# A change to a kernel

A Trainium2 kernel in raw Bass. Each change is traced through the code before it is run; then its result is given, and at the end why.

## The inputs

From the reference program:

~~~python
D_MODEL = 1024
BATCH = 1
SEQ = 256
DEPTH = 1
CTX_LEN = 256
GRID_W = 64
D_MIX = D_MODEL
HEAD_DIM = 64
D_POOL = D_MIX // 4
D_RWKV = (D_MIX - D_POOL) // 2
D_HGRN = D_MIX - D_POOL - D_RWKV
POOL_WINDOWS = (2, 4, 8, 16)
N_POOL_GROUPS = len(POOL_WINDOWS)
POOL_GROUP = D_POOL // N_POOL_GROUPS
H_RWKV = D_RWKV // HEAD_DIM
H_HGRN = D_HGRN // HEAD_DIM
LORA_W = 64
LORA_A = 64
N_DIR = 2
HGRN_CHUNK = 32
D_RWKV_IN = 3 * D_RWKV + N_DIR * (LORA_W + LORA_A)
D_IN = D_POOL + D_RWKV_IN + 2 * D_HGRN + N_DIR * D_HGRN + D_MIX
ALPHA = float((2 * DEPTH) ** 0.25)
BETA = float((8 * DEPTH) ** -0.25)
LN_EPS = 1e-5
GN_EPS = 64e-5
RMS_EPS = 1e-6
DEPTH_2 = 2
SB_HEADS = 8
FOX_HEADS = 8
DSA_HEADS = 8
DSA_KV_HEADS = 2
DSA_GROUP = DSA_HEADS // DSA_KV_HEADS
IDX_HEADS = 4
IDX_DIM = 64
BRANCH_WIDTH = SB_HEADS * HEAD_DIM
N_BRANCH = 3
D_FF = 4 * D_MODEL
ROPE_THETA = 500000.0
ROT_DIM = HEAD_DIM // 4
Q_BLOCK = 128
TOPK_MAX = 256
NORM_EPS = 1e-6
COL_TOTAL = sum(COL_SIZES)
def setup_inputs(seed=0):
    out = dict(first_inputs(seed))
    for name, value in second_inputs(seed + 1).items():
        if name != "x":
            out[name + "_2"] = value
    return out
def setup_inputs(seed=0):
    import zlib
    import numpy as np
    out = dict(_drawn_inputs(seed))
    spreads = {}
    factors = {'rwkv_a0': 4.52,
     'rwkv_gn_g': 3.821,
     'rwkv_gn_b': 5.895,
     'hgrn_norm_g': 3.7,
     'g_final_2': 7.443,
     'pool_scale': 3.165}
    for name, (base, spread) in spreads.items():
        noise = np.random.default_rng([zlib.crc32(name.encode()), seed]).standard_normal(out[name].shape)
        drawn = base * np.exp(spread * noise) if base else spread * noise
        out[name] = jnp.asarray(drawn.astype(out[name].dtype))
    for name, factor in factors.items():
        out[name] = (out[name] * factor).astype(out[name].dtype)
    return out
~~~

## The kernel

This version passes the check below. Parts that the changes do not touch are left out, as marked.

~~~python
import collections
from contextlib import ExitStack
import numpy as np
import concourse.bass as bass
from concourse import mybir
F32 = mybir.dt.float32
I32 = mybir.dt.int32
ALU = mybir.AluOpType
ACT = mybir.ActivationFunctionType
AX = mybir.AxisListType.X
P = 128
D = 1024
KT = D // P
T = 256
HALF = 64
MODC = 3 * D
N_RW = 384
JT = N_RW // P
# ... lines 19 to 29 left out
SLOTS = 3
NB = 8
CONST = {}
FIRST_CONST = 3 * P
def constants():
# ... lines 35 to 53 left out
    for g, win in enumerate((2, 4, 8, 16)):
        left, right = win // 2, win - 1 - win // 2
        row, x = np.arange(P) // 64, np.arange(P) % 64
        lo, hi = np.maximum(x - left, 0), np.minimum(x + right, 63)
# ... lines 58 to 75 left out
STACK_A = [("mod_b", 24), ("rwkv_w0", 6), ("rwkv_a0", 6), ("rwkv_k_k", 3), ("rwkv_k_a", 3), ("rwkv_r_k", 6),
           ("rwkv_gn_g", 3), ("rwkv_gn_b", 3), ("hgrn_lb_logits", 6), ("hgrn_norm_g", 3), ("pool_scale", 2),
           ("ln_g", 8), ("ln_b", 8), ("rwkv_shift", 33)]
STACK_B = [("g_mix_2", 16), ("g_mlp_2", 16), ("g_final_2", 8)]
ROWS_A = sum(n for _, n in STACK_A)
ROWS_B = sum(n for _, n in STACK_B)
COL = {}
for _n, (_name, _rows) in enumerate(STACK_A + STACK_B):
# ... lines 84 to 93 stand in the diff
            [(0, 0, 512)], [(0, 512, 512)], [(0, 1024, 512)],
            [(0, 1536, 512)], [(0, 2048, 512)], [(0, 2560, 512)]] + [[(0, 4172 + 512 * n, 512)] for n in range(6)]
N_IN = len(LAYER_IN)
# ... lines 97 to 106 stand in the diff
        self.filled = sem(name + "_filled")
        self.emptied = {"A": sem(name + "_emptied_act"), "D": sem(name + "_emptied_dve")}
        self.at = {g: k for k, (g, _) in enumerate(plan) if g}
        self.n_filled = sum(1 for g, _ in plan if g)
        self.n_emptied = {e: sum(1 for g, x in plan if g and x == e) for e in "AD"}
        assert not loops or len(plan) % banks == 0
    def bank(self, g):
        return self.first + self.at[g] % self.banks
    def _full(self, g):
        return sum(1 for x, _ in self.plan[:self.at[g] + 1] if x)
    def _empty(self, g):
        e = self.plan[self.at[g]][1]
        return e, sum(1 for x, y in self.plan[:self.at[g] + 1] if x and y == e)
    def start(self, eng, which):
        if self.loops:
            sem, n = (self.filled, self.n_filled) if which == "P" else (self.emptied[which], self.n_emptied[which])
            eng.sem_inc(sem, n)
    def wait_filled(self, eng, g, it=0, before=0):
        n = self._full(g) + (0 if before or not self.loops else self.n_filled)
        eng.wait_ge(self.filled, it * self.n_filled + n)
    def wait_emptied(self, eng, g, it=0, before=0):
        e, n = self._empty(g)
        n += 0 if before or not self.loops else self.n_emptied[e]
        eng.wait_ge(self.emptied[e], it * self.n_emptied[e] + n)
    def wait_free(self, pe, g, it=0):
        k, before = self.at[g] - self.banks, 0
        while k < 0 or not self.plan[k][0]:
            if k < 0:
                if not self.loops or before:
                    return
                k, before = k + len(self.plan), 1
            else:
                k -= self.banks
        self.wait_emptied(pe, self.plan[k][0], it, before)
    def wait_all(self, eng):
        for e in "AD":
            if self.n_emptied[e]:
                eng.wait_ge(self.emptied[e], self.n_emptied[e] * (self.loops + 1 if self.loops else 1))
class Pool:
    def __init__(self, sem, name, plan, first, banks):
        self.filled = sem(name + "_filled")
        self.emptied = {"A": sem(name + "_emptied_act"), "D": sem(name + "_emptied_dve")}
        self.first, self.at, self.fill, self.empty, self.before = first, {}, {}, {}, {}
        at, held, met = 0, [None] * banks, {"A": 0, "D": 0}
        for g, e, n in plan:
            at = (at + at % n) % banks
            met[e] += 1
            self.at[g], self.fill[g], self.empty[g] = at, len(self.fill) + 1, (e, met[e])
            self.before[g] = [h for h in held[at:at + n] if h]
            held[at:at + n] = [g] * n
            at = (at + n) % banks
        self.met = met
    def bank(self, g):
        return self.first + self.at[g]
    def wait_filled(self, eng, g):
        eng.wait_ge(self.filled, self.fill[g])
    def wait_emptied(self, eng, g):
        e, n = self.empty[g]
        eng.wait_ge(self.emptied[e], n)
    def wait_free(self, pe, g):
        for e in "AD":
            last = [self.empty[h][1] for h in self.before[g] if self.empty[h][0] == e]
            if last:
                pe.wait_ge(self.emptied[e], max(last))
    def wait_all(self, eng):
# ... lines 172 to 188 stand in the diff
        steps.append((x, met[x] // n, met[x] % n))
# ... lines 190 to 193 left out
def run_streams(**streams):
    for x, _, _ in order_of_streams():
        next(streams[x])
# ... lines 197 to 205 stand in the diff
    "I": [x for l in range(1, 7) for x in ([(f"i{l}{d}", "A", 1) for d in range(2)],
                                           [(f"{y}{l}{d}", "D", 1) for d in range(2) for y in ("xt" if l < 6 else "x")])],
# ... lines 208 to 216 left out
def pool_of(x, j, k):
# ... lines 218 to 221 left out
    return {"T": "tail", "E": "prepare", "Y": "prepare", "N": "hgrn", "Q": "hgrn", "H": "hgrn", "M": "out"}.get(x, "rwkv")
def plan_of(pool):
# ... lines 224 to 233 stand in the diff
def plan_layer():
    p = [("ss1", "A", 1), ("qc0", "A", 1), ("qc1", "A", 1), ("kc", "A", 1), ("qi", "A", 1), ("vc", "A", 1), ("ki", "A", 1), ("wi", "D", 1),
# ... lines 236 to 252 left out
class LayerPool(Pool):
    def wait_filled(self, eng, g, l):
        Pool.wait_filled(self, eng, (g, l))
    def wait_emptied(self, eng, g, l):
        Pool.wait_emptied(self, eng, (g, l))
    def wait_free(self, pe, g, l):
        Pool.wait_free(self, pe, (g, l))
    def bank(self, g, l):
        return Pool.bank(self, (g, l))
# ... lines 262 to 266 left out
def build(nc, a, out, first=True, second=True, dump=None):
    ctx = ExitStack()
    with ctx:
        sems = {}
        def sem(name):
            if name not in sems:
                sems[name] = ctx.enter_context(nc.semaphore(name))
            return sems[name]
        arena = ctx.enter_context(nc.sbuf_tensor("arena", [P, 207 * 256], F32))
        top = [0]
        def take(n, shape=None):
            v = arena[:, top[0]:top[0] + n]
            top[0] += n
            assert top[0] <= 207 * 256, top[0]
            if shape:
                names = "abcd"[:len(shape)]
                v = v.rearrange("p (" + " ".join(names) + ") -> p " + " ".join(names),
                                **{x: s for x, s in zip(names, shape)})
            return v
        psum = ctx.enter_context(nc.psum_tensor("psum", [P, NB, 512], F32))
        ring = take(SLOTS * KT * 512, (SLOTS, KT, 512))
        const = take(N_CONST)
        cols = take(ROWS_A + ROWS_B)
        xr = take(KT * T, (KT, T))
        cos, sin = take(T), take(T)
# ... lines 292 to 298 left out
        def cst(name):
            o, n, of_layers = CONST[name]
            return (const2 if of_layers else const)[:, o:o + n]
# ... lines 302 to 305 left out
        us = take(11 * 512, (11, 512))
# ... lines 307 to 315 left out
        modc = take(48, (24, 2))
        silu_c = take(16, (KT, 2))
# ... lines 318 to 321 left out
        pos_i = take(T).bitcast(I32)
        dmid, nmid, ecol = take(8, (2, 4)), take(8, (2, 4)), take(16, (2, 2, 4))
        share = top[0]
        hq = take(JT * T, (JT, T))
        hi = take(JT * 512, (JT, 512))
        hz = take(6 * 512, (6, 512))
# ... lines 328 to 335 left out
        se = take(2 * T, (2, T))
# ... lines 337 to 346 left out
        cross = iback.rearrange("p (h d t) -> p h d t", h=2, d=2)
# ... lines 348 to 355 stand in the diff
        assert top[0] <= late
# ... lines 357 to 363 stand in the diff
        top[0] = late
        xt = take(KT * 512, (KT, 512))
        pv = take(2 * T, (2, T))
        pooled = take(2 * T, (2, T))
        top[0] = base
        ht = take(KT * T, (KT, T))
        gt = take(24 * T, (24, T))
# ... lines 371 to 400 left out
        assert KT * T + 32 * T <= (2 * KT + 36) * T
# ... lines 402 to 408 stand in the diff
        hg = Pool(sem, "hgrn", plan_of("hgrn"), 6, 2)
        wo = Pool(sem, "mixed_out", [(f"wo{n}", "D", 1) for n in range(4)], 4, 4)
        rd = Banks(sem, "read", PLAN_READ)
        ly = LayerPool(sem, "layer", [((g, l), e, n) for l in range(LAYERS) for g, e, n in plan_layer()], 0, NB)
        en = Banks(sem, "end", PLAN_END)
        s_slot = [sem(f"slot{s}_landed") for s in range(SLOTS)]
        s_used = sem("chunks_used")
        s_const = sem("constants_landed")
        s_tables = sem("tables_landed")
        s_in = sem("inputs_landed")
        s_out = sem("out_landed")
        def bank(b, g, l=None):
            return psum[:, b.bank(g) if l is None else b.bank(g, l), :]
        def two(b, g, n0=0, n1=512, rows=slice(0, P), l=None):
# ... lines 423 to 434 left out
        def ht_flat(k):
            return ht[:, k, :]
# ... lines 437 to 443 stand in the diff
            return dict(xr=xr, ht=ht)
        N_SMALL = len(STACK_A) + len(STACK_B) + 6
        block = ctx.enter_context(nc.Block())
# ... lines 447 to 473 stand in the diff
                else:
                    before, end = divmod(l * LAYER_CHUNKS + i - SLOTS, LAYER_CHUNKS)
                    if CHUNK_ENDS[end]:
                        ly.wait_filled(sp, CHUNK_ENDS[end], before)
                    else:
                        sp.wait_ge(sem("down_read"), 6 * before + (end - 28 - (end > 31)) + 1)
                for dst, src in pieces:
                    sp.dma_start(dst, src).then_inc(s_slot[n % SLOTS], 16)
# ... lines 482 to 562 left out
        def prepare_tensor(pe, j, take_bank, turn):
            for x, w, src in (("w", wup, us[:, 9, :]), ("a", aup, us[:, 10, :])):
                if x == "w" and j == 0:
                    pe.wait_ge(sem("tanh_ready"), 1)
# ... lines 567 to 570 left out
                    yield
# ... lines 572 to 578 stand in the diff
            for d in range(2):
                mm = pe.matmul(b[:, 0:T], cst("blocks"), bt[:, d, :], start=d == 0, stop=d == 1)
# ... lines 581 to 583 left out
        def score_tensor(pe, j, take_bank, turn):
# ... lines 585 to 596 left out
            if j == 0:
                tl.wait_all(pe)
# ... lines 599 to 1014 left out
        def _(pe):
            ident, ones, blocks = cst("ident"), cst("ones"), cst("blocks")
            def used():
                pe.drain().then_inc(s_used, 1)
            def take_bank(b, g, it=None):
                if it is None:
                    b.wait_free(pe, g)
                else:
                    b.wait_free(pe, g, it)
                return bank(b, g, it)
            def turn(dst, src):
                n = src.shape[0]
                return pe.transpose(dst, src, ident[0:n, 0:n])
            def parameter_columns():
                pe.wait_ge(s_in, 16 * N_SMALL)
                for g, st, n in (("colsA", stackA, ROWS_A), ("colsB", stackB, ROWS_B)):
                    turn(take_bank(setup, g)[:, 0:n], st[0:n, :]).then_inc(setup.filled, 1)
            def raw_latent():
                pe.wait_ge(sem("x_landed"), 32)
                for g in range(4):
                    b = take_bank(setup, f"xr{g}")
                    for k in range(2):
                        for m in range(2):
                            o = k * T + m * P
                            mm = turn(b[:, o:o + P], x4[:, 2 + m, (2 * g + k) * P:(2 * g + k + 1) * P])
                    mm.then_inc(setup.filled, 1)
            pe.wait_ge(s_const, 16)
            pe.wait_ge(sem("c_landed"), 32)
# ... lines 1043 to 1088 stand in the diff
                        for t in range(2):
                            for k in range(KT):
# ... lines 1091 to 1097 stand in the diff
                            mm = pe.matmul(b[:, 0:T], xt[:, k, T + m * P:T + (m + 1) * P], w[:, k, 0:T], start=k == 0, stop=k == KT - 1)
# ... lines 1099 to 1110 stand in the diff
                        for gg in range(2):
                            g = 2 * n + gg
                            for m in range(2):
                                mm = pe.matmul(b[gg * HALF:(gg + 1) * HALF, m * P:(m + 1) * P], pv[:, m, g * HALF:(g + 1) * HALF],
# ... lines 1115 to 1122 stand in the diff
                        tl.wait_emptied(pe, f"pool{n}_0")
                        for gg in range(2):
# ... lines 1125 to 1130 stand in the diff
                    yield
                run_streams(T=tail_tensor(), E=turns_of(prepare_tensor, pe, take_bank, turn), S=turns_of(score_tensor, pe, take_bank, turn),
                            L=turns_of(full_tensor, pe, take_bank, turn), I=turns_of(inverse_tensor, pe, take_bank, turn),
                            C=turns_of(chain_tensor, pe, take_bank, turn), Y=turns_of(read_tensor, pe, take_bank, turn),
                            H=turns_of(hgrn_tensor, pe, take_bank, turn), Q=turns_of(hgrn_out_tensor, pe, take_bank, turn),
# ... lines 1136 to 1142 stand in the diff
                                       skip_group_check=True)
# ... lines 1144 to 1158 left out
            else:
                pe.sem_inc(s_used, len(FIRST))
                pe.wait_ge(setup.emptied["D"], 1)
                pe.sem_inc(setup.filled, 4)
# ... lines 1163 to 1260 left out
        def prepare_scalar(act, j, copy, done, emptied):
# ... lines 1262 to 1288 left out
            act.drain()
# ... lines 1290 to 1293 left out
            for d in range(2):
                act.wait_ge(sem("e_cumulated"), 2 * j + d + 1)
                for c in range(4):
                    q = slice(c * P, (c + 1) * P)
                    act.activation(sw[:, d, q], sw[:, d, q], ACT.Exp, scale=-DECAY, bias=dmid[:, d, c:c + 1])
                    if c >= 2:
# ... lines 1300 to 1305 stand in the diff
                done("e_decays")
# ... lines 1307 to 1309 left out
        def score_scalar(act, j, copy, done, emptied):
            if j == 0:
                act.wait_ge(sem("zeroed"), 1)
            def tokens(g, dst):
# ... lines 1314 to 1412 left out
        def _(act):
            def copy(dst, src, scale=1.0):
                return act.activation(dst, src, ACT.Copy, scale=scale)
            def done(name):
                act.drain().then_inc(sem(name), 1)
            def emptied(b, ins):
# ... lines 1419 to 1432 stand in the diff
                done("silu_ready")
# ... lines 1434 to 1489 stand in the diff
                            Y=turns_of(read_scalar, act, copy, done, emptied), H=turns_of(hgrn_scalar, act, copy, done, emptied),
                            Q=turns_of(hgrn_out_scalar, act, copy, done, emptied), N=turns_of(rwkv_out_scalar, act, copy, done, emptied),
                            M=nothing(len(GROUPS["M"])))
                act.activation(rstd_ln[:, 0:1], one_, ACT.Ln)
                for k in range(KT):
                    act.wait_ge(sem("centred"), k + 1)
                    act.activation(sq[:, k, :], xr[:, k, :], ACT.Square).then_inc(sem("ln_squared"), 1)
                rd.wait_filled(act, "lnvar")
                emptied(rd, act.activation(rstd_ln, bank(rd, "lnvar")[:, 0:T], ACT.Ln, bias=eps(LN_EPS), scale=1.0 / D))
                act.drain()
# ... lines 1500 to 1516 left out
        def gained(dve, gain, ready, ks):
            for k in ks:
                dve.tensor_scalar(raw[:, k, :], xr[:, k, :], gain[:, k:k + 1], None, ALU.mult).then_inc(sem(ready), 1)
        def normed(dve, fence, ready):
            dve.reciprocal(rsq, rsq)
# ... lines 1522 to 1535 stand in the diff
            dve.wait_ge(sem("lb_exp"), 1)
# ... lines 1537 to 1541 left out
            fence()
# ... lines 1543 to 1549 stand in the diff
                if t < JT:
# ... lines 1551 to 1560 left out
            for d in range(2):
                o = COL["rwkv_r_k"] + JT * d
                dve.tensor_copy(rc[:, :, 3 + d:4 + d], cols[:, o:o + JT].unsqueeze(2))
            fence()
# ... lines 1565 to 1579 stand in the diff
                        S=turns_of(score_vector, dve, done, emptied, bc, fence), L=turns_of(full_vector, dve, done, emptied, bc, fence),
                        I=turns_of(inverse_vector, dve, done, emptied, bc, fence), C=turns_of(chain_vector, dve, done, emptied, bc, fence),
                        Y=turns_of(read_vector, dve, done, emptied, bc, fence), H=turns_of(hgrn_vector, dve, done, emptied, bc, fence),
# ... lines 1583 to 1585 left out
            for n in range(4):
                wo.wait_filled(dve, f"wo{n}")
                for t in range(2):
                    k = 2 * n + t
                    ins = dve.scalar_tensor_tensor(xr[:, k, :], bank(wo, f"wo{n}")[:, t * T:(t + 1) * T], modc[:, 2 * KT + k, 0:1],
                                                   xr[:, k, :], ALU.mult, ALU.add)
                    ins.then_inc(sem("summed"), 1)
            rd.wait_filled(dve, "lnsum")
            fence()
            for k in range(KT):
                dve.scalar_tensor_tensor(xr[:, k, :], bank(rd, "lnsum")[:, 0:T], -1.0 / D, xr[:, k, :], ALU.mult, ALU.add).then_inc(
                    sem("centred"), 1)
            fence()
            dve.sem_inc(rd.emptied["D"], 1)
            dve.wait_ge(sem("ln_scaled"), 1)
            gain = cols[:, COL["g_mix_2"]:COL["g_mix_2"] + KT]
# ... lines 1602 to 1606 left out
        def prepare_vector(dve, j, done, emptied, bc, fence):
# ... lines 1608 to 1640 left out
            done("e_bonus")
# ... lines 1642 to 1647 stand in the diff
                dve.scalar_tensor_tensor(la[:, d, :], la[:, d, :], -1.0, cl[:, d, :], ALU.mult, ALU.mult)
# ... lines 1649 to 1828 left out
        def layer_vector(dve, l, done, emptied, bc, fence):
# ... lines 1830 to 1926 left out
            for b_ in range(3):
                for n in range(4):
# ... lines 1929 to 1931 left out
                    gate = gt[:, 8 * b_ + 2 * n:8 * b_ + 2 * n + 2, :]
# ... lines 1933 to 1967 left out
        def _(dve):
            def done(name):
                dve.drain().then_inc(sem(name), 1)
            def emptied(b, ins):
                ins.then_inc(b.emptied["D"], 1)
# ... lines 1973 to 1982 left out
            setup.wait_filled(dve, "colsC")
            emptied(setup, dve.tensor_copy(ccol, bank(setup, "colsC")[:, 0:16].rearrange("p (s k) -> p s k", s=2)))
            done("c_columns")
            dve.wait_ge(sem("x_landed"), 32)
# ... lines 1987 to 1993 left out
            for g in range(4):
                setup.wait_filled(dve, f"xr{g}")
                emptied(setup, dve.tensor_copy(xr[:, 2 * g:2 * g + 2, :], bank(setup, f"xr{g}").rearrange("p (a t) -> p a t", a=2)))
            if first:
                dve.wait_ge(sem("std_ready"), 1)
                dve.reciprocal(rstd4, rstd4)
                fence()
# ... lines 2001 to 2029 stand in the diff
            emptied(setup, dve.tensor_copy(cols[:, ROWS_A:], bank(setup, "colsB")[:, 0:ROWS_B]))
# ... lines 2031 to 2033 left out
            else:
                dve.sem_inc(sem("residual_ready"), KT)
# ... lines 2036 to 2071 left out
~~~

## The check

Each version is built for the chip and then run in the instruction-level simulator with its race detector on. The run must end, and the outputs must be finite and agree with the reference within bounds. A version can fail by a data race, a semaphore race, a deadlock, NaN or inf, wrong values, a read of memory that it has not written, or a refusal by the build. The simulator fills memory that was never written with NaN and refuses most reads of bytes that still belong to an earlier tile.

## Change 1, to the kernel above

~~~diff
--- before.py
+++ after.py
@@ -84,10 +84,11 @@
     COL[_name] = sum(n for _, n in (STACK_A + STACK_B)[:_n])
 def rows_of(w, k0, k1, c0, c1):
     return w[k0 * P:k1 * P, c0:c1].rearrange("(k p) n -> p k n", p=P)
-FIRST = ([("mod_w", 512 * n, 512 * n + 512) for n in range(6)]
-         + [("w_in", a, b) for a, b in ((256, 768), (768, 1280), (1280, 1664), (1664, 2176), (2176, 2688),
-                                        (2688, 3200), (0, 256), (3200, 3712), (3712, 4224))]
-         + [("w_out", 0, 512), ("w_out", 512, 1024)])
+FIRST = [("mod_w", 0, 512, 0), ("mod_w", 512, 1024, 1), ("mod_w", 1024, 1536, 2), ("mod_w", 1536, 2048, 0),
+         ("w_in", 256, 768, 1), ("w_in", 768, 1280, 2), ("w_in", 1280, 1664, 0),
+         ("w_in", 1664, 2176, 2), ("w_in", 2176, 2688, 0), ("w_in", 2688, 3200, 2),
+         ("w_in", 0, 256, 0), ("mod_w", 2048, 2560, 2), ("mod_w", 2560, 3072, 0), ("w_in", 3200, 3712, 2), ("w_in", 3712, 4224, 0),
+         ("w_out", 0, 512, 1), ("w_out", 512, 1024, 0)]
 LAYER_IN = [[(0, 3080, 512)],
             [(0, 3592, 64), (64, 3592, 64), (128, 3656, 64), (192, 3656, 64), (256, 3848, 256)],
             [(0, 3720, 128), (128, 4104, 64), (192, 4104, 64), (256, 4168, 4), (260, 3072, 8), (324, 3072, 8)],
@@ -97,10 +98,12 @@
 LAYER_CHUNKS = N_IN + 3 + 2 + 8 + 8
 assert LAYER_CHUNKS % SLOTS == 0
 PIECES = [1] * len(FIRST) + [len(x) for x in LAYER_IN] + [1] * (LAYER_CHUNKS - N_IN)
+SLOT = [x[3] for x in FIRST] + [n % SLOTS for n in range(len(FIRST), len(FIRST) + LAYER_CHUNKS)]
 def landed(n):
-    return 16 * sum(PIECES[m] for m in range(n % SLOTS, n + 1, SLOTS))
+    return 16 * sum(PIECES[m] for m in range(n + 1) if SLOT[m] == SLOT[n])
 SLOT_PER_LAYER = [16 * sum(PIECES[len(FIRST) + i] for i in range(LAYER_CHUNKS) if (len(FIRST) + i) % SLOTS == s)
                   for s in range(SLOTS)]
+USERS_BEFORE = [max([m for m in range(n) if SLOT[m] == SLOT[n]], default=-1) + 1 for n in range(len(FIRST) + SLOTS)]
 class Banks:
     def __init__(self, sem, name, plan, loops=0, first=0, banks=NB):
         self.plan, self.loops, self.first, self.banks = plan, loops, first, banks
@@ -172,17 +175,17 @@
         for e in "AD":
             if self.met[e]:
                 eng.wait_ge(self.emptied[e], self.met[e])
-TAIL = "TETETEETEEHEHTEHEHTHETH"
+TAIL = "TTETETTTTTTTTETETEETEEHTETEHTHTHTETHTEH"
 def order_of_streams():
     turns, steps = list(TAIL), []
     for j in range(JT):
         more = j + 1 < JT
-        turns += list("SSS" + "ILHIHILHIHILHIHL")
+        turns += list("SSS" + "ILHILHILHILH")
         if more:
             n = "N" if j else ""
-            turns += list(f"IEQ{n}IEQ{n}IEQ{n}IEIEQ{n}EQ{n}IEQ{n}" + "CECHCHECHCHECHCHC" + "Y")
+            turns += list("IEHIEH" + f"IEQ{n}IEQ{n}IQ{n}IEQ{n}IEQ{n}IQ{n}" + "CECEHCEHCEHCHCHECHCE" + "Y")
         else:
-            turns += list("IQNIQNIQNIQNQNIQNIM" + "CMCMCMCMCMCMCMCM" + "YMNNMNMNNMMMMN")
+            turns += list("IHIH" + "IQNIQNIQNIQNIQNIQNM" + "CMCMCMCMCMCMCMCM" + "YMNNMNMNNMMMMN")
     met = collections.Counter()
     for x in turns:
         n = len(GROUPS[x])
@@ -197,9 +200,10 @@
     for x in streams.values():
         assert next(x, None) is None
 GROUPS = {
-    "T": [[("pv0", "D", 1), ("pv1", "D", 1)], [("g0", "A", 1)], [("g1", "A", 1)], [("pool0", "A", 1), ("pool1", "A", 1)],
-          [("g2", "A", 1)], [("pmix0", "D", 1), ("pmix1", "D", 1)], [("g3", "A", 1)]],
-    "E": [[("w0", "A", 1), ("w1", "A", 1)], [("a0", "A", 1), ("a1", "A", 1), ("kk", "A", 1)], [], [], [], [], [], [], [("bonus", "D", 1)], []],
+    "T": [[(f"fh{t}", "A", 1)] for t in range(12)]
+         + [[("pv0", "D", 1), ("pv1", "D", 1)], [("gt0", "D", 1)], [("pool0", "A", 1), ("pool1", "A", 1)], [("gt1", "D", 1)],
+            [("g0", "A", 1)], [("g1", "A", 1)], [("pmix0", "D", 1), ("pmix1", "D", 1)], [("g2", "A", 1)], [("g3", "A", 1)]],
+    "E": [[("w0", "A", 1), ("w1", "A", 1)], [("a0", "A", 1), ("a1", "A", 1), ("kk", "A", 1)], [], [], [], [], [], [], [], [], [("bonus", "D", 1)], []],
     "S": [[("vtok", "A", 1)] + [(f"{x}{d}", "A", 1) for d in range(2) for x in ("ktok", "btok")],
           [(f"{x}{d}", e, 2) for d in range(2) for x, e in (("up", "D"), ("low", "A"))], [(f"t0{d}", "A", 1) for d in range(2)]],
     "L": [[(f"lk{d}", "D", 2)] for d in range(2)] + [[(f"akb{d}", "D", 2)] for d in range(2)],
@@ -224,10 +228,9 @@
     return [(f"{g}_{j}", e, n) for x, j, k in order_of_streams() for g, e, n in GROUPS[x][k] if pool_of(x, j, k) == pool]
 def padded(plan, banks=NB):
     return plan + [(None, None)] * (-len(plan) % banks)
-PLAN_SETUP = ([("colsC", "D")] + [(f"mod{n}", "A") for n in range(4)] + [(f"xr{g}", "D") for g in range(4)]
-              + [(f"mod{n}", "A") for n in range(4, 6)]
-              + [("colsA", "D"), ("colsB", "D"), ("modT", "D")] + [(f"xt{k}", "A") for k in range(KT)]
-              + [(f"u{t}", "D") for t in range(11)] + [(f"fh{t}", "A") for t in range(12)])
+PLAN_SETUP = ([("colsC", "D"), ("mod0", "A"), ("mod1", "A")] + [(f"xr{g}", "D") for g in range(4)] + [("mod2", "A"), ("mod3", "A")]
+              + [("colsA", "D"), ("colsB", "D"), ("modT", "D")] + [(f"u{t}", "D") for t in range(11)])
+PLAN_TOKENS = [(f"xt{k}", "AD"[k % 2], 1) for k in range(KT)]
 PLAN_READ = [("lnsum", "D"), ("lnvar", "A")]
 PAIRS = [(x, p) for x in "BAC" for p in range(HEADS // 2)]
 FOX_ROWS = 72
@@ -348,8 +351,8 @@
         ktok, hstate = take(4 * P, (2, 2, P)), take(2 * P, (2, P))
         end_first = top[0]
         slots = [ring[:, n].rearrange("p k n -> p (k n)") for n in range(SLOTS)]
-        sw, la, cl, km = [slots[0][:, n * 1024:(n + 1) * 1024].rearrange("p (d t) -> p d t", d=2) for n in range(4)]
-        nd, n6, xh, xth = [slots[1][:, n * 1024:(n + 1) * 1024].rearrange("p (d u t) -> p d u t", d=2, t=HALF) for n in range(4)]
+        sw, la, cl, km = [slots[1][:, n * 1024:(n + 1) * 1024].rearrange("p (d t) -> p d t", d=2) for n in range(4)]
+        nd, n6, xh, xth = [slots[0][:, n * 1024:(n + 1) * 1024].rearrange("p (d u t) -> p d u t", d=2, t=HALF) for n in range(4)]
         xf, lkm = [slots[2][:, n * 2048:(n + 1) * 2048].rearrange("p (d u t) -> p d u t", d=2, t=P) for n in range(2)]
         top[0] = safe
         rstd_ln = take(T)
@@ -357,7 +360,7 @@
         top[0] = share
         x4 = take(4 * D, (4, D))
         stackA, stackB, stackC = take(P), take(P), take(P)
-        mrow = take(MODC)
+        mrow = take(2 * D)
         stats = take(4 * 12, (4, 2, 6))
         mv = take(8, (4, 2))
         assert top[0] <= late
@@ -402,7 +405,8 @@
         raw = arena[:, raw0:raw0 + KT * T].rearrange("p (k t) -> p k t", t=T)
         gfb = arena[:, raw0 + 4 * T:raw0 + 8 * T]
         fin = arena[:, base + KT * T:base + KT * T + 2 * D].rearrange("p (m n) -> p m n", m=2)
-        setup = Banks(sem, "setup", PLAN_SETUP)
+        setup = Banks(sem, "setup", PLAN_SETUP, first=4, banks=4)
+        xp = Pool(sem, "tokens", PLAN_TOKENS, 0, 4)
         tl = Pool(sem, "tail", plan_of("tail"), 0, 4)
         rw = Pool(sem, "rwkv", plan_of("rwkv"), 0, 4)
         ep = Pool(sem, "prepare", plan_of("prepare"), 4, 2)
@@ -437,7 +441,7 @@
         def seqs(ap):
             return ap.rearrange("p (s t) -> p s t", t=T)
         def use_chunk(pe, n, l=0):
-            s = n % SLOTS
+            s = SLOT[n]
             pe.wait_ge(s_slot[s], l * SLOT_PER_LAYER[s] + landed(n))
             return ring[:, s]
         def vars_of():
@@ -447,27 +451,28 @@
         @block.sync
         def _(sp):
             sp.dma_start(const[:, 0:FIRST_CONST], a["const"][:, 0:FIRST_CONST]).then_inc(s_const, 16)
-            for n, (w, c0, c1) in enumerate(FIRST):
-                if not first:
-                    sp.sem_inc(s_slot[n % SLOTS], 16)
-                    if n == 1:
-                        sp.dma_start(const[:, FIRST_CONST:], a["const"][:, FIRST_CONST:]).then_inc(s_tables, 16)
-                    continue
-                if n >= SLOTS:
-                    sp.wait_ge(s_used, n - SLOTS + 1)
+            for n, (w, c0, c1, s) in enumerate(FIRST):
+                if USERS_BEFORE[n]:
+                    sp.wait_ge(s_used, USERS_BEFORE[n])
+                if n == 2:
+                    for i, name in enumerate(("ctx", "x")):
+                        sp.dma_start(x4[:, 2 * i:2 * i + 2, :], a[name][0].rearrange("(m p) d -> p m d", p=P)).then_inc(sem("x_landed"), 16)
+                if n == 6:
+                    sp.dma_start(const[:, FIRST_CONST:], a["const"][:, FIRST_CONST:]).then_inc(s_tables, 16)
                 if n == 15:
                     ep.wait_filled(sp, f"btok1_{JT - 1}")
                     rw.wait_filled(sp, f"akb1_{JT - 1}")
                 if n == 16:
                     rw.wait_emptied(sp, f"x61_{JT - 1}")
-                sp.dma_start(ring[:, n % SLOTS, :, 0:c1 - c0], rows_of(a[w][0], 0, KT, c0, c1)).then_inc(
-                    s_slot[n % SLOTS], 16)
-                if n == 1:
-                    sp.dma_start(const[:, FIRST_CONST:], a["const"][:, FIRST_CONST:]).then_inc(s_tables, 16)
+                k0 = 0
+                if n == 0:
+                    k0 = KT // 2
+                    sp.dma_start(ring[:, s, 0:k0, 0:c1 - c0], rows_of(a[w][0], 0, k0, c0, c1)).then_inc(sem("first_half_landed"), 16)
+                sp.dma_start(ring[:, s, k0:KT, 0:c1 - c0], rows_of(a[w][0], k0, KT, c0, c1)).then_inc(s_slot[s], 16)
             def chunk(l, i, pieces):
                 n = len(FIRST) + i
                 if l == 0 and i < SLOTS:
-                    sp.wait_ge(s_used, n - SLOTS + 1)
+                    sp.wait_ge(s_used, USERS_BEFORE[n])
                     if i == 0:
                         rw.wait_emptied(sp, f"u31_{JT - 1}")
                         rw.wait_filled(sp, f"y_{JT - 1}")
@@ -572,7 +577,7 @@
             pe.wait_ge(sem("e_squared"), j + 1)
             pe.matmul(take_bank(ep, f"kk_{j}"), cst("blocks"), rn, start=True, stop=True).then_inc(ep.filled, 1)
             yield
-            for _ in range(6):
+            for _ in range(8):
                 yield
             pe.wait_ge(sem("e_bonus"), j + 1)
             b = take_bank(ep, f"bonus_{j}")
@@ -1043,46 +1048,49 @@
             turn(take_bank(setup, "colsC")[:, 0:16], stackC[0:16, :]).then_inc(setup.filled, 1)
             if first:
                 pe.wait_ge(sem("silu_ready"), 1)
-                for n in range(6):
-                    if n == 4:
-                        raw_latent()
-                    w = use_chunk(pe, n)
+                def modulation(n):
+                    w = ring[:, SLOT[n]]
                     b = take_bank(setup, f"mod{n}")
                     for k in range(KT):
+                        if n == 0 and k == 0:
+                            pe.wait_ge(sem("first_half_landed"), 16)
+                        elif k == (0 if n else KT // 2):
+                            use_chunk(pe, n)
                         mm = pe.matmul(b[0:2, :], silu_c[:, k, :], w[:, k, :], start=k == 0, stop=k == KT - 1)
                     mm.then_inc(setup.filled, 1)
                     used()
+                def normalised(ks):
+                    for k in ks:
+                        b = take_bank(xp, f"xt{k}")
+                        for m in range(4):
+                            mm = turn(b[:, m * P:(m + 1) * P], x4[:, m, k * P:(k + 1) * P])
+                        mm.then_inc(xp.filled, 1)
+                modulation(0)
+                modulation(1)
+                raw_latent()
+                modulation(2)
+                pe.wait_ge(sem("tokens_normalised"), 1)
+                normalised(range(KT // 2))
+                modulation(3)
                 parameter_columns()
                 b = take_bank(setup, "modT")
-                setup.wait_emptied(pe, "mod5")
-                for t in range(24):
+                setup.wait_emptied(pe, "mod3")
+                for t in range(2 * KT):
                     mm = turn(b[:, 2 * t:2 * t + 2], mrow[0:2, t * P:(t + 1) * P])
                 mm.then_inc(setup.filled, 1)
-                pe.wait_ge(s_tables, 16)
-                pe.wait_ge(sem("tokens_normalised"), 1)
-                for k in range(KT):
-                    b = take_bank(setup, f"xt{k}")
-                    for m in range(4):
-                        mm = turn(b[:, m * P:(m + 1) * P], x4[:, m, k * P:(k + 1) * P])
-                    mm.then_inc(setup.filled, 1)
-                def project(g, w, c0, n0=0, n1=512):
-                    b = take_bank(setup, g)
+                normalised(range(KT // 2, KT))
+                def project(b, t, n, w, c0):
+                    n0 = T if t < JT else 0
                     for k in range(KT):
-                        if g == "u0":
-                            setup.wait_emptied(pe, f"xt{k}")
-                        mm = pe.matmul(b[:, n0:n1], w[:, k, c0:c0 + P], xt[:, k, n0:n1], start=k == 0, stop=k == KT - 1)
+                        if n == 4 and t == 0:
+                            xp.wait_emptied(pe, f"xt{k}")
+                        mm = pe.matmul(b[:, n0:512], w[:, k, c0:c0 + P], xt[:, k, n0:512], start=k == 0, stop=k == KT - 1)
                     return mm
                 for chunk in range(3):
-                    w = use_chunk(pe, 6 + chunk)
+                    w = use_chunk(pe, 4 + chunk)
                     for t in range(4 if chunk < 2 else 3):
-                        project(f"u{4 * chunk + t}", w, t * P, T if 4 * chunk + t < JT else 0).then_inc(setup.filled, 1)
+                        project(take_bank(setup, f"u{4 * chunk + t}"), 4 * chunk + t, 4 + chunk, w, t * P).then_inc(setup.filled, 1)
                     used()
-                for chunk in range(3):
-                    w = use_chunk(pe, 9 + chunk)
-                    for t in range(4):
-                        project(f"fh{4 * chunk + t}", w, t * P, T if 4 * chunk + t < JT else 0).then_inc(setup.filled, 1)
-                    used()
-                setup.wait_all(pe)
                 def tail_tensor():
                     def gate(n, w):
                         b = take_bank(tl, f"g{n}_0")
@@ -1091,7 +1099,22 @@
                                 mm = pe.matmul(b[:, t * T:(t + 1) * T], w[:, k, (2 * (n % 2) + t) * P:(2 * (n % 2) + t + 1) * P],
                                                xt[:, k, T:2 * T], start=k == 0, stop=k == KT - 1)
                         mm.then_inc(tl.filled, 1)
-                    w = use_chunk(pe, 12)
+                    for t in range(12):
+                        if t % 4 == 0:
+                            w = use_chunk(pe, 7 + t // 4)
+                        project(take_bank(tl, f"fh{t}_0"), t, 7 + t // 4, w, t % 4 * P).then_inc(tl.filled, 1)
+                        if t % 4 == 3:
+                            used()
+                        yield
+                    def gain(i):
+                        w = use_chunk(pe, 11 + i)
+                        b = take_bank(tl, f"gt{i}_0")
+                        for n in range(4):
+                            for k in range(KT):
+                                mm = pe.matmul(b[:, 2 * n:2 * n + 2], w[:, k, n * P:(n + 1) * P], silu_c[:, k, :], start=k == 0, stop=k == KT - 1)
+                        mm.then_inc(tl.filled, 1)
+                        used()
+                    w = use_chunk(pe, 10)
                     for m in range(2):
                         b = take_bank(tl, f"pv{m}_0")
                         for k in range(KT):
@@ -1099,12 +1122,9 @@
                         mm.then_inc(tl.filled, 1)
                     used()
                     yield
-                    w = use_chunk(pe, 13)
-                    gate(0, w)
+                    gain(0)
                     yield
-                    gate(1, w)
-                    used()
-                    yield
+                    pe.wait_ge(s_tables, 16)
                     tl.wait_emptied(pe, "pv1_0")
                     for n in range(2):
                         b = take_bank(tl, f"pool{n}_0")
@@ -1115,8 +1135,13 @@
                                                cst(f"pool{g}"), start=True, stop=True)
                         mm.then_inc(tl.filled, 1)
                     yield
-                    w = use_chunk(pe, 14)
-                    gate(2, w)
+                    gain(1)
+                    yield
+                    w = use_chunk(pe, 13)
+                    gate(0, w)
+                    yield
+                    gate(1, w)
+                    used()
                     yield
                     for n in range(2):
                         b = take_bank(tl, f"pmix{n}_0")
@@ -1125,6 +1150,9 @@
                             h = slice(gg * HALF, (gg + 1) * HALF)
                             mm = pe.matmul(b[h, 0:T], pw[h, n, :], pooled[h, n, :], start=True, stop=True)
                         mm.then_inc(tl.filled, 1)
+                    yield
+                    w = use_chunk(pe, 14)
+                    gate(2, w)
                     yield
                     gate(3, w)
                     used()
@@ -1136,7 +1164,7 @@
                             N=turns_of(rwkv_out_tensor, pe, take_bank, turn), M=mixed_out_tensor(pe))
                 pe.wait_ge(sem("y_mixed"), JT)
                 for n in range(4):
-                    w = ring[:, (15 + n // 2) % SLOTS]
+                    w = ring[:, SLOT[15 + n // 2]]
                     for t in range(2):
                         c = (2 * (n % 2) + t) * P
                         mm = pe.matmul(bank(wo, f"wo{n}")[:, t * T:(t + 1) * T], w[:, 4, c:c + P], mix[:, 4, :], start=False, stop=True,
@@ -1300,6 +1328,7 @@
                         act.activation(pl[:, d, (c - 2) * P:(c - 1) * P], cl[:, d, q], ACT.Exp, scale=-DECAY, bias=dmid[:, d, c:c + 1])
                 act.activation(ecol[:, j % 2, d], ecol[:, j % 2, d], ACT.Exp)
                 act.drain()
+                yield
                 for c in range(4):
                     q = slice(c * P, (c + 1) * P)
                     act.activation(cl[:, d, q], cl[:, d, q], ACT.Exp, scale=DECAY, bias=nmid[:, d, c:c + 1])
@@ -1419,14 +1448,12 @@
                 ins.then_inc(b.emptied["A"], 1)
             def angles():
                 act.wait_ge(sem("angles_ready"), 1)
-                act.activation(sin, ht_flat(0), ACT.Sin)
-                act.activation(cos, ht_flat(1), ACT.Sin)
+                act.activation(sin, se[:, 0, :], ACT.Sin)
+                act.activation(cos, se[:, 1, :], ACT.Sin)
                 done("rotary_ready")
             for n, name in enumerate(("c", "c_ctx")):
                 v = a[name] if name == "c_ctx" else a[name].rearrange("b n -> (b n)")
                 act.dma_start(stackC[KT * n:KT * (n + 1), :], v.rearrange("(t p) -> t p", p=P)).then_inc(sem("c_landed"), 16)
-            for n, name in enumerate(("ctx", "x")):
-                act.dma_start(x4[:, 2 * n:2 * n + 2, :], a[name][0].rearrange("(m p) d -> p m d", p=P)).then_inc(sem("x_landed"), 16)
             if first:
                 act.wait_ge(sem("c_columns"), 1)
                 act.activation(silu_c, ccol.rearrange("p s k -> p k s"), ACT.Silu)
@@ -1434,56 +1461,57 @@
                 act.wait_ge(sem("stats_ready"), 1)
                 act.activation(rstd4.unsqueeze(2), mv[:, :, 1:2], ACT.Sqrt, bias=eps(LN_EPS))
                 done("std_ready")
-                for n in range(6):
+                for n in range(4):
                     setup.wait_filled(act, f"mod{n}")
                     emptied(setup, copy(mrow[0:2, 512 * n:512 * n + 512], bank(setup, f"mod{n}")[0:2, :]))
-                angles()
                 act.wait_ge(sem("modulation_ready"), 1)
-                for k in range(KT):
-                    setup.wait_filled(act, f"xt{k}")
-                    b = bank(setup, f"xt{k}")
+                for k in range(0, KT, 2):
+                    xp.wait_filled(act, f"xt{k}")
+                    b = bank(xp, f"xt{k}")
                     for s in range(2):
                         ins = act.activation(xt[:, k, s * T:(s + 1) * T], b[:, s * T:(s + 1) * T], ACT.Identity,
                                              bias=modc[:, k, 1 - s:2 - s], scale=modc[:, KT + k, 1 - s:2 - s])
-                    emptied(setup, ins)
+                    emptied(xp, ins)
                 act.wait_ge(sem("lb_shifted"), 1)
                 act.activation(lbw, lbw, ACT.Exp)
                 done("lb_exp")
-                for t in range(12):
-                    if t == 4:
-                        act.wait_ge(sem("shifted"), 1)
-                        act.activation(us[:, 9, :], us[:, 9, :], ACT.Tanh)
-                        done("tanh_ready")
-                    setup.wait_filled(act, f"fh{t}")
-                    b = bank(setup, f"fh{t}")
-                    if t < 3:
-                        ins = copy(hq[:, t, :], b[:, T:2 * T])
-                    elif t < 6:
-                        ins = copy(hi[:, t - 3, :], b)
-                    else:
-                        ins = copy(hz[:, t - 6, :], b)
-                    emptied(setup, ins)
+                angles()
+                act.wait_ge(sem("shifted"), 1)
+                act.activation(us[:, 9, :], us[:, 9, :], ACT.Tanh)
+                done("tanh_ready")
                 def tail_scalar():
                     def gate(n):
                         tl.wait_filled(act, f"g{n}_0")
                         emptied(tl, act.activation(mix[:, 2 * n:2 * n + 2, :], bank(tl, f"g{n}_0").rearrange("p (a t) -> p a t", a=2), ACT.Silu))
+                    for t in range(12):
+                        tl.wait_filled(act, f"fh{t}_0")
+                        b = bank(tl, f"fh{t}_0")
+                        if t < 3:
+                            ins = copy(hq[:, t, :], b[:, T:2 * T])
+                        elif t < 6:
+                            ins = copy(hi[:, t - 3, :], b)
+                        else:
+                            ins = copy(hz[:, t - 6, :], b)
+                        emptied(tl, ins)
+                        act.drain()
+                        yield
+                    yield
+                    yield
+                    for n in range(2):
+                        tl.wait_filled(act, f"pool{n}_0")
+                        emptied(tl, copy(pooled[:, n, :], bank(tl, f"pool{n}_0")[:, 0:T]))
+                    yield
                     yield
                     gate(0)
                     yield
                     gate(1)
                     yield
-                    for n in range(2):
-                        tl.wait_filled(act, f"pool{n}_0")
-                        emptied(tl, copy(pooled[:, n, :], bank(tl, f"pool{n}_0")[:, 0:T]))
                     yield
                     gate(2)
-                    yield
                     yield
                     gate(3)
                     yield
                 act.wait_ge(sem("columns_ready"), 1)
-                act.wait_ge(s_used, 13)
-                act.drain()
                 run_streams(T=tail_scalar(), E=turns_of(prepare_scalar, act, copy, done, emptied),
                             S=turns_of(score_scalar, act, copy, done, emptied), L=turns_of(full_scalar, act, copy, done, emptied),
                             I=turns_of(inverse_scalar, act, copy, done, emptied), C=turns_of(chain_scalar, act, copy, done, emptied),
@@ -1522,14 +1550,44 @@
             fence()
             for k in range(KT):
                 dve.tensor_tensor(ht[:, k, :], raw[:, k, :], rsq, ALU.mult).then_inc(sem(ready), 1)
+        def angles_vector(dve, done, fence):
+            dve.wait_ge(s_tables, 16)
+            ang, turns = se[:, 0, :], se[:, 1, :]
+            dve.tensor_copy(ang, pos_i)
+            fence()
+            dve.tensor_scalar(ang, ang, cst("freq"), None, ALU.mult)
+            fence()
+            dve.tensor_scalar(turns, ang, float(0.5 / np.pi), None, ALU.mult)
+            big = float(3 << 22)
+            for x in (big, -big):
+                fence()
+                dve.tensor_scalar(turns, turns, x, None, ALU.add)
+            two_pi_hi = 6.28125
+            for x in (two_pi_hi, float(2 * np.pi - two_pi_hi)):
+                fence()
+                dve.scalar_tensor_tensor(ang, turns, -x, ang, ALU.mult, ALU.add)
+            fence()
+            dve.tensor_scalar(ang, ang, 3.1415925, -3.1415925, ALU.min, ALU.max)
+            fence()
+            dve.scalar_tensor_tensor(turns, ang, -1.0, ang, ALU.mult, ALU.max)
+            fence()
+            dve.tensor_scalar(turns, turns, -1.0, float(np.pi / 2), ALU.mult, ALU.add)
+            done("angles_ready")
         def first_vector(dve, done, emptied, bc, fence):
             setup.wait_filled(dve, "modT")
             mb = cols[:, COL["mod_b"]:COL["mod_b"] + 24]
-            emptied(setup, dve.tensor_tensor(modc, bank(setup, "modT")[:, 0:48].rearrange("p (a b) -> p a b", b=2),
-                                             mb.unsqueeze(2).to_broadcast([P, 24, 2]), ALU.add))
+            emptied(setup, dve.tensor_tensor(modc[:, 0:2 * KT], bank(setup, "modT")[:, 0:4 * KT].rearrange("p (a b) -> p a b", b=2),
+                                             mb[:, 0:2 * KT].unsqueeze(2).to_broadcast([P, 2 * KT, 2]), ALU.add))
             fence()
             dve.tensor_scalar(modc[:, KT:2 * KT, :], modc[:, KT:2 * KT, :], 1.0, None, ALU.add)
             done("modulation_ready")
+            for k in range(1, KT, 2):
+                xp.wait_filled(dve, f"xt{k}")
+                b = bank(xp, f"xt{k}")
+                for s in range(2):
+                    ins = dve.tensor_scalar(xt[:, k, s * T:(s + 1) * T], b[:, s * T:(s + 1) * T], modc[:, KT + k, 1 - s:2 - s],
+                                            modc[:, k, 1 - s:2 - s], ALU.mult, ALU.add)
+                emptied(xp, ins)
             lg = cols[:, COL["hgrn_lb_logits"]:COL["hgrn_lb_logits"] + 6]
             dve.tensor_tensor(lbw, lg, lg, ALU.subtract)
             done("lb_shifted")
@@ -1543,7 +1601,7 @@
             dve.tensor_scalar(lbc[:, :, 0:1], lbw.unsqueeze(2), 0.0, None, ALU.max)
             fence()
             dve.tensor_scalar(lbc[:, :, 1:2], lbc[:, :, 0:1], -1.0, 1.0, ALU.mult, ALU.add)
-            dve.wait_ge(sem("rotary_ready"), 1)
+            angles_vector(dve, done, fence)
             for t in range(11):
                 setup.wait_filled(dve, f"u{t}")
                 b, u = seqs(bank(setup, f"u{t}")), seqs(us[:, t, :])
@@ -1565,15 +1623,29 @@
             dve.tensor_scalar(rc[:, :, 2:3], rc[:, :, 2:3], -1.0, 1.0, ALU.mult, ALU.add)
             done("columns_ready")
             def tail_vector():
+                def gain(i):
+                    tl.wait_filled(dve, f"gt{i}_0")
+                    r = slice(2 * KT + 4 * i, 2 * KT + 4 * i + 4)
+                    emptied(tl, dve.tensor_tensor(modc[:, r], bank(tl, f"gt{i}_0")[:, 0:8].rearrange("p (a b) -> p a b", b=2),
+                                                  mb[:, r].unsqueeze(2).to_broadcast([P, 4, 2]), ALU.add))
+                for _ in range(12):
+                    yield
                 for m in range(2):
                     tl.wait_filled(dve, f"pv{m}_0")
                     emptied(tl, dve.tensor_copy(pv[:, m, :], bank(tl, f"pv{m}_0")[:, 0:T]))
-                for _ in range(5):
-                    yield
+                yield
+                gain(0)
+                yield
+                yield
+                gain(1)
+                yield
+                yield
+                yield
                 for n in range(2):
                     tl.wait_filled(dve, f"pmix{n}_0")
                     emptied(tl, dve.scalar_tensor_tensor(mix[:, n, :], bank(tl, f"pmix{n}_0")[:, 0:T], col("pool_scale", n),
                                                          mix[:, n, :], ALU.mult, ALU.mult))
+                yield
                 yield
                 yield
             run_streams(T=tail_vector(), E=turns_of(prepare_vector, dve, done, emptied, bc, fence),
@@ -1642,6 +1714,7 @@
             yield
             for d in range(2):
                 dve.tensor_tensor(la[:, d, :], kn, la[:, d, :], ALU.mult)
+                yield
                 dve.wait_ge(sem("e_decays"), 2 * j + d + 1)
                 dve.tensor_tensor(km[:, d, :], km[:, d, :], cl[:, d, :], ALU.mult)
                 fence()
@@ -2001,29 +2074,6 @@
                 for i in range(4):
                     dve.tensor_scalar(x4[:, i, :], x4[:, i, :], mv[:, i, 0:1], rstd4[:, i:i + 1], ALU.subtract, ALU.mult)
                 done("tokens_normalised")
-            dve.wait_ge(s_tables, 16)
-            dve.wait_ge(s_in, 16 * N_SMALL)
-            ang, turns = ht[:, 0, :], ht[:, 1, :]
-            dve.tensor_copy(ang, pos_i)
-            fence()
-            dve.tensor_scalar(ang, ang, cst("freq"), None, ALU.mult)
-            fence()
-            dve.tensor_scalar(turns, ang, float(0.5 / np.pi), None, ALU.mult)
-            big = float(3 << 22)
-            for x in (big, -big):
-                fence()
-                dve.tensor_scalar(turns, turns, x, None, ALU.add)
-            two_pi_hi = 6.28125
-            for x in (two_pi_hi, float(2 * np.pi - two_pi_hi)):
-                fence()
-                dve.scalar_tensor_tensor(ang, turns, -x, ang, ALU.mult, ALU.add)
-            fence()
-            dve.tensor_scalar(ang, ang, 3.1415925, -3.1415925, ALU.min, ALU.max)
-            fence()
-            dve.scalar_tensor_tensor(turns, ang, -1.0, ang, ALU.mult, ALU.max)
-            fence()
-            dve.tensor_scalar(turns, turns, -1.0, float(np.pi / 2), ALU.mult, ALU.add)
-            done("angles_ready")
             setup.wait_filled(dve, "colsA")
             emptied(setup, dve.tensor_copy(cols[:, 0:ROWS_A], bank(setup, "colsA")[:, 0:ROWS_A]))
             setup.wait_filled(dve, "colsB")
~~~

### Trace

1. The hunks in order:
- FIRST gains an explicit slot, and mod_w 2048/2560 move to indices 11 and 12.
- SLOT, landed and USERS_BEFORE replace `n % SLOTS`.
- TAIL, the turn strings and GROUPS T/E are reordered; T gains fh0-11, gt0 and gt1, and E gains two steps.
- PLAN_SETUP shrinks and moves to banks 4-7; PLAN_TOKENS is new on banks 0-3.
- sw/la/cl/km swap ring slots with nd/n6/xh/xth; mrow shrinks to 2*D.
- The sync queue takes the x4 DMA, the tables DMA at n 6, and a split of chunk 0.
- The PE setup is reordered; fh and the gains go into the tail.
- ACT/DVE halves follow: xt split by parity, angles in se, three waits removed (rotary_ready, `s_used` 13, DVE `s_in`).

2. Do chunk indices match PE use? PE calls used() after modulation 0,1,2,3, the u chunks 4,5,6, fh 7,8,9, pv 10, gain 11,12, gates 13,14. That is FIRST's order, with the right columns: 256.. for u, 1664.. for fh, 0..256 for pv, 2048 and 2560 for gain. Indices hold.

3. Slot reuse. USERS_BEFORE is 3→1, 4→2, 5→3, 6→4, 7→6, 8→7, 14→13, 15→5, 16→15, 17→14, 18→17, 19→16. Each names the last user of that slot, and `pe.drain().then_inc(s_used, 1)` is a completion count. len(FIRST) is 17, so layer chunk 17 has slot 2, equal to `n % SLOTS` in chunk(). For slot 0, landed(3) is 32: chunk 0's second half gives 16, and its first half goes to first_half_landed. Among the FIRST chunks, no two DMAs on one slot semaphore are in flight together.

4. Scratch in the ring. Slot 1 (sw, la, cl, km) is free once chunk 4 is used. E starts with w0, issued on PE after the u chunks; the TensorE page says matmuls complete in program order, so w0's filled count covers chunk 4's reads. Slot 1 is refilled by n 15, behind btok1 and akb1, formerly the waits for slot 0 with the same tiles. n 16 refills slot 0 behind x61, whose matmuls read xth there. The swap and the waits moved together. Who makes "zeroed", and after which count, is in left-out lines.

5. Stream counts. TAIL has 21 T, 12 E and 6 H. T has 12+9 = 21 groups. tail_tensor yields 12, then pv, gain0, pool, gain1, g0, g1, pmix, g2, g3: 21. tail_scalar gives 12+9, and tail_vector 12 plus nine yields, with pmix in the seventh. E goes from 10 to 12: tensor range(6)→range(8), scalar and vector one more yield for each d. The middle string gives 2+4+6 = 12 E. H is 6+12+12+6 = 36, twelve per j. The final `next(x, None) is None` assert has no visible reason to fire.

6. PSUM. setup's plan order colsC, mod0, mod1, xr0-3, mod2, mod3, colsA, colsB, modT, u matches PE. It lies in banks 4-7 and xp in 0-3. xt4 waits for xt0 emptied, but ACT and DVE empty those only after modT; modT is issued before `normalised(range(KT // 2, KT))`, so there is no cycle. Can fh0 enter bank 0 while xt4 is still read? `if n == 4 and t == 0: xp.wait_emptied(pe, f"xt{k}")` runs for all eight k, so no.

7. setup.wait_all(pe) is gone: can w0 enter bank 4 over u8? w0 waits for tanh_ready, which ACT raises after "shifted". That DVE signal is in left-out lines, but the Tanh input us[:, 9] needs u9, and DVE takes u in order. u10 sits in bank 6, used by hgrn only after many E steps. No printed fault.

8. Angles. pos_i is read with no s_in wait on DVE, but DVE has taken colsA, which PE filled after `pe.wait_ge(s_in, 16 * N_SMALL)`. cst("freq") has the s_tables wait. se may overlie mrow or x4; DVE has by then waited for modT and xt7 filled, so PE has finished those reads. ACT reads se before raising tanh_ready, upstream of E. PE's own s_tables wait moved late, yet tanh_ready also implies DVE's.

9. xt by parity. DVE's tensor_scalar reads one PSUM bank with [P,1] scalars from modc, drained by `done("modulation_ready")`. It gives value*scale + shift, the same arithmetic as ACT's Identity with bias. Legal.

10. Gains. Each n accumulates eight k into columns 2n..2n+2 of one bank. Does the next start clear the earlier sums? The PSUM page says a first matmul clears only bits, and the groups run one after another, so finished sums stay. The output is weights.T @ silu_c, shape [128,2], added to mb rows 16+4i..19+4i: the same elements as the old modT path. mb is in first_vector's scope, enclosing tail_vector.

11. The mix multiply. DVE at pmix reads mix[:, n], which ACT writes in gate(0), and waits only for `tl.wait_filled(dve, f"pmix{n}_0")`. Formerly PE's pmix waited for pool emptied, and ACT copied pool after gate 0. Now ACT copies pool before gate(0), so that chain no longer covers the write.

12. Do tail banks restore it? Counting by four: pool0 is 3, pool1 0, gt1 1, g0 2, g1 3, pmix0 0, pmix1 1. pmix0 waits for pool1 and pmix1 for gt1, neither of which is g0. What remains is the H turns: TAIL puts T17 (g0), H3, T18 (g1), H4, T19 (pmix). If DVE or PE waits in H3 or H4 on an ACT signal raised after gate(0), the order returns. Those hgrn bodies are left out. A twelve-step stream among ACT, PE and DVE would commonly have such a handover in two steps, but it is not shown.

13. fh on ACT: each copy into hq/hi/hz is followed by act.drain(). The x4 bytes beneath were read by PE before fh filled. DVE's H reads come after E steps that wait on later ACT signals. mrow's 2*D holds four 512-column copies exactly.

14. Weighing: slots, counts, banks and gains agree. The riskiest access is DVE's read of mix[:, 0:2] at pmix, which no printed line orders after gate(0); only the left-out hgrn handovers between T17 and T19 can close it. If they do not, a data race would be met first. The rest was moved consistently, so a pass is the likelier forecast, with that race as the main alternative.

Verdict before the run: it passes the check (chance of passing: 63 in 100).

### Result

The version passed the check.

## Why change 1 passed

A near version failed with a data race:

~~~text
RaceCondition: Single-core race (core 0)
READ(arena) without proper synchronization with prior op WRITE(arena) which is Activation instruction #35, but this READ is only synchronized with Activation instructions through #33.
Prior Instruction I-7614 : ACT Activation wait:S[tail_filled]>=10 out=[dt.float32@arena_set+33278:[[52992, 128], [1, 512]]] in=[dt.float32@psum_set+512:[[4096, 128], [1, 512]], 0, 1, 0] func=ActivationFunctionType.Copy  update:S[tail_emptied_act]++1
Current Instruction I-7623 : ACT Activation out=[dt.float32@arena_set+39165:[[52992, 128], [-1, 256]]] in=[dt.float32@arena_set+33278:[[52992, 128], [1, 256]], 0, 1, 0] func=ActivationFunctionType.Sigmoid 
~~~

From that version to this one:

~~~diff
--- before.py
+++ after.py
@@ -1494,4 +1494,5 @@
                             ins = copy(hz[:, t - 6, :], b)
                         emptied(tl, ins)
+                        act.drain()
                         yield
                     yield
~~~

The place where the near version broke is on ACT itself. The fh copies into hq, hi and hz used to run before `run_streams`, fenced by `act.wait_ge(s_used, 13)` and `act.drain()`. The change removes both lines and moves the copies into tail_scalar, whose later neighbours on ACT include the hgrn steps.

The line that keeps it right is `act.drain()` after `emptied(tl, ins)`, before the yield. The near version differs only by lacking it. Its message names the pair. I-7614 is a Copy with `S[tail_filled]>=10`; the tenth tail fill is fh9, so its destination is hz[:, 3, :]. I-7623 is an ACT Sigmoid reading 256 elements from the same start, 33278, synchronized only through #33 while the write is #35. The Sigmoid is in `prepare_scalar`, in left-out lines.

The rule comes from the message: an earlier place on the same queue did not count as synchronization for a read of just-written SBUF. Copies reach other engines through drained signals or semaphores, but an ACT-to-ACT read needed this drain. Of the other moves, ring slots are guarded through USERS_BEFORE, and PSUM banks 0 to 3 through `xp.wait_emptied(pe, f"xt{k}")`; for banks 4 to 7, where `setup.wait_all(pe)` was removed, the order runs partly through left-out lines. What the missing drain would do on a chip is not run.

The trace in hindsight. The forecast was right. Step 13 saw the deciding line, `act.drain()`, but closed on the wrong reader. Its words "DVE's H reads come after E steps that wait on later ACT signals" miss the read that needed the drain: the message shows an ACT Sigmoid reading what an ACT Copy wrote. The E-step handover it cites is printed only in part.

The slot, bank and turn counts recount correctly: 21 T, 12 E and 6 H in TAIL.

Steps 11 and 12 left the mix multiply after gate(0) open and leaned on a guess about left-out hgrn bodies. The pass settles that the detector found it ordered; which line orders it stays unseen. Steps 4 and 7 also touched left-out lines ("zeroed", "shifted").

To carry over. When copies move from a fenced setup phase into an interleaved stream, check for later readers on the same engine as well as on others, and look for the drain that replaces the removed fence.
